# A change to a kernel

A Trainium2 kernel in raw Bass. Each change is traced through the code before it is run; then its result is given, and at the end why.

## The inputs

From the reference program:

~~~python
D_MODEL = 1024
BATCH = 1
SEQ = 256
DEPTH = 1
CHUNK = 64
N_LEFT_CHUNKS = 8
BAND = (N_LEFT_CHUNKS + 1) * CHUNK
ATT_HEADS = 8
HEAD_DIM = 64
ATT_WIDTH = ATT_HEADS * HEAD_DIM
MAX_REL = 128
SGU_BLOCK = 128
SGU_GROUPS = 8
SGU_WIDTH = 512
SGU_GROUP_DIM = SGU_WIDTH // SGU_GROUPS
IN_WIDTH = 3 * ATT_WIDTH + 2 * SGU_WIDTH
N_BRANCHES = 2
N_EXPERTS = 32
TOP_K = 4
D_EXPERT = D_MODEL
SWIGLU_LIMIT = 7.0
SWIGLU_ALPHA = 1.702
EXPERT_BLOCK = 256
N_MOD = 6
EPS = 1e-6
kernel_name = "hybrid_chunk_attn_gmlp_moe_block"
_drawn_inputs = setup_inputs
def setup_inputs(seed: int = 0) -> dict:
    key = jax.random.key(seed)
    ks = jax.random.split(key, 26)
    L, D = DEPTH, D_MODEL
    def nrm(k, shape, scale):
        return jax.random.normal(k, shape, jnp.float32) * scale
    return {
        "x": nrm(ks[0], (BATCH, SEQ, D), 1.0),
        "c": nrm(ks[1], (BATCH, D), 1.0),
        "w_ada": nrm(ks[2], (L, D, N_MOD * D), D ** -0.5),
        "b_ada": nrm(ks[3], (L, N_MOD * D), 0.02),
        "g_pre_mix": 1.0 + nrm(ks[4], (L, D), 0.05),
        "g_post_mix": 1.0 + nrm(ks[5], (L, D), 0.05),
        "w_in": nrm(ks[6], (L, D, IN_WIDTH), D ** -0.5),
        "rel_bias": nrm(ks[7], (L, ATT_HEADS, 2 * MAX_REL + 1), 0.5),
        "sgu_ln_g": 1.0 + nrm(ks[8], (L, SGU_WIDTH), 0.05),
        "sgu_ln_b": nrm(ks[9], (L, SGU_WIDTH), 0.02),
        "w_spatial": nrm(ks[10], (L, SGU_GROUPS, SGU_BLOCK, SGU_BLOCK), 0.5 * SGU_BLOCK ** -0.5),
        "b_spatial": 1.0 + nrm(ks[11], (L, SGU_GROUPS, SGU_BLOCK), 0.1),
        "w_branch_a": nrm(ks[12], (L, ATT_WIDTH, D), ATT_WIDTH ** -0.5),
        "w_branch_b": nrm(ks[13], (L, SGU_WIDTH, D), SGU_WIDTH ** -0.5),
        "w_gate": nrm(ks[14], (L, D, N_BRANCHES * D), D ** -0.5),
        "b_gate": nrm(ks[15], (L, N_BRANCHES * D), 0.02),
        "w_out": nrm(ks[16], (L, D, D), D ** -0.5),
        "g_pre_ffn": 1.0 + nrm(ks[17], (L, D), 0.05),
        "g_post_ffn": 1.0 + nrm(ks[18], (L, D), 0.05),
        "w_router": nrm(ks[19], (L, D, N_EXPERTS), D ** -0.5),
        "b_router": nrm(ks[20], (L, N_EXPERTS), 0.01),
        "w_gate_up": nrm(ks[21], (L, N_EXPERTS, D, 2 * D_EXPERT), D ** -0.5),
        "b_gate_up": nrm(ks[22], (L, N_EXPERTS, 2 * D_EXPERT), 0.02),
        "w_down": nrm(ks[23], (L, N_EXPERTS, D_EXPERT, D), D_EXPERT ** -0.5),
        "b_down": nrm(ks[24], (L, N_EXPERTS, D), 0.02),
    }
def setup_inputs(seed=0):
    import zlib
    import numpy as np
    out = dict(_drawn_inputs(seed))
    spreads = {}
    factors = {'b_gate': 4.127, 'b_gate_up': 6.096, 'b_down': 8.0, 'sgu_ln_g': 3.2, 'sgu_ln_b': 3.494}
    for name, (base, spread) in spreads.items():
        noise = np.random.default_rng([zlib.crc32(name.encode()), seed]).standard_normal(out[name].shape)
        drawn = base * np.exp(spread * noise) if base else spread * noise
        out[name] = __import__('jax').numpy.asarray(drawn.astype(out[name].dtype))
    for name, factor in factors.items():
        out[name] = (out[name] * factor).astype(out[name].dtype)
    return out
~~~

## The kernel

This version passes the check below. Parts that the changes do not touch are left out, as marked.

~~~python
from contextlib import ExitStack
import concourse.bass as bass
from concourse import mybir
ALU = mybir.AluOpType
ACT = mybir.ActivationFunctionType
F32 = mybir.dt.float32
I32 = mybir.dt.int32
BF16 = mybir.dt.bfloat16
AX = mybir.AxisListType
P = 128
TOK, D = 256, 1024
TT = TOK // P
KD = D // P
AW = 512
KA = AW // P
HEADS, HD = 8, 64
NREL = 257
GROUPS = 8
NMOD = 6
# ... lines 20 to 26 left out
LIMIT, ALPHA, EPS = 7.0, 1.702, 1e-6
NEG = -1e30
TAKEN, FILLER = -3e38, 3e38
RANK, COUNT = 2 * NEXP, 4 * NEXP
BW = 3 * P
PAGE = 4096
PAIR = 2 * P
RING = 5
PAGES = [("dve", "ada", 0, 0), ("dve", "ada", 0, 1), ("dve", "ada", 1, 0), ("dve", "ada", 1, 1)]
# ... lines 36 to 46 left out
def page_of(name, part=0, half=0):
    return [n for n, pg in enumerate(PAGES) if pg[1:] == (name, part, half)][0]
def consumed(n):
    who, name, i, _ = PAGES[n]
    if who == "dve":
        return "dve_page", sum(1 for pg in PAGES[:n + 1] if pg[0] == "dve")
    if name in ("ba", "bb"):
        return "branch", KD
# ... lines 55 to 61 stand in the diff
    with ExitStack() as ctx:
        def sb(name, shape, dt=F32):
            return ctx.enter_context(nc.sbuf_tensor(name, shape, dt))
        def psum(name, shape):
            return ctx.enter_context(nc.psum_tensor(name, shape, F32))
        def sem(name):
            return ctx.enter_context(nc.semaphore(name))
        arena = sb("arena", [P, 11 * PAGE])
        def page(n, cols=PAGE):
            return arena[:, n * PAGE:n * PAGE + cols]
        def part(start, cols):
            return arena[:, start:start + cols]
        at5 = 5 * PAGE
        x_hat = part(at5, TT * D).rearrange("p (t d) -> p t d", t=TT)
        vv = part(at5 + 2048, TT * AW).rearrange("p (t w) -> p t w", t=TT)
        ws = part(at5 + 3072, GROUPS * P).rearrange("p (g s) -> p g s", g=GROUPS)
        at6 = 6 * PAGE
        qT = part(at6, KA * TOK).rearrange("p (m t) -> p m t", m=KA)
        kT = part(at6 + 1024, KA * TOK).rearrange("p (m t) -> p m t", m=KA)
# ... lines 81 to 88 stand in the diff
        at8 = 8 * PAGE
        x_sb = part(at8, TT * D).rearrange("p (t d) -> p t d", t=TT)
        hT = part(at8 + 2048, KD * TOK).rearrange("p (k t) -> p k t", k=KD)
        mergedT = hT
        gates = part(at8 + 4096, 2 * KD * TOK).rearrange("p (m t) -> p m t", m=2 * KD)
        shift = part(at8 + 8192, D)
        scale = part(at8 + 9216, D)
# ... lines 96 to 101 left out
        mod_rows = part(at8 + 5376, P)[0:2 * KD, :]
# ... lines 103 to 108 left out
        acc = h_sb
        gain2 = sb("gain2", [P, D])
        ident = sb("ident", [P, P])
        ones = sb("ones", [P, P])
        iota = sb("iota", [P, TOK])
# ... lines 114 to 123 left out
        work = sb("work", [P, 3200])
        prob = work[:, 0:2 * BW].rearrange("p (b k) -> p b k", b=2)
        probT = work[:, 768:768 + BW]
        ln_g = work[:, 1152:1152 + AW]
        ln_b = work[:, 1664:1664 + AW]
        wr = work[:, 2176:2176 + KD * NEXP].rearrange("p (k e) -> p k e", k=KD)
        before = work[:, 2432:2432 + P]
        wr_shift = work[:, 2560:2560 + KD * NEXP].rearrange("p (k e) -> p k e", k=KD)
        scale_col = work[:, 2816:2816 + KD]
# ... lines 133 to 138 stand in the diff
        actT = work[:, 2176:2688]
        selgT = work[:, 896:1152].rearrange("p (t n) -> p t n", t=TT)
        y_sb = work[:, 1152:1664]
        hg = work[:, 1664:2176]
        glu = work[:, 1664:2176].rearrange("p (h n) -> p h n", h=2)
        lin = work[:, 2176:2688].rearrange("p (h n) -> p h n", h=2)
        sig = work[:, 2688:3200].rearrange("p (h n) -> p h n", h=2)
# ... lines 146 to 150 left out
        c_act = small[:, 0:8]
# ... lines 152 to 166 left out
        mix_gain = small[:, 136:144]
        ffn_gain = small[:, 144:152]
        mix_scale = small[:, 152:160]
        mix_shift = small[:, 160:168]
# ... lines 171 to 175 left out
        expert_rank = small[0:NEXP, 136:137]
        UP, TOKS, TURN = (0, 1), 2, 3
        pp = psum("pp", [P, 4, 512])
        po = psum("po", [P, 4, 512])
        bias_rows = nc.dram_tensor("bias_rows", [HEADS, BW], F32)
# ... lines 181 to 187 stand in the diff
        s_brow, s_bfill, s_brows, s_bias, s_bmask = (sem("s_brow"), sem("s_bfill"), sem("s_brows"),
# ... lines 189 to 195 stand in the diff
        s_ssx, s_xr, s_xhat, s_xT = sem("s_ssx"), sem("s_xr"), sem("s_xhat"), sem("s_xT")
        s_mixcol, s_hTa, s_hTv = sem("s_mixcol"), sem("s_hTa"), sem("s_hTv")
        s_proj, s_projev = sem("s_proj"), sem("s_projev")
        s_mv, s_lnsq, s_lnn, s_lng, s_lnd = sem("s_mv"), sem("s_lnsq"), sem("s_lnn"), sem("s_lng"), sem("s_lnd")
        s_sgu, s_yb = sem("s_sgu"), sem("s_yb")
# ... lines 201 to 238 left out
        def page_src(n):
            _, name, i, half = PAGES[n]
# ... lines 241 to 249 left out
        def page_k(n, k):
            cols = D if PAGES[n][1] in ("ada", "wo", "ba", "bb") else AW
            return page(n % RING)[:, k * cols:(k + 1) * cols]
        def page_landed(eng, n):
            eng.wait_ge(s_page[n % RING], 16 * (n // RING + 1))
        def page_free(eng, n):
            signal, count = consumed(n)
            eng.wait_ge({"dve_page": s_dve_page, "branch": s_br, "wo": s_wo, "proj": s_proj}[signal], count)
        def branch_bank(m):
            return pp[:, (m + 2) % 4, :]
        def xT_bank(k):
            return po[:, k // 2, (k % 2) * TOK:(k % 2 + 1) * TOK]
        block = ctx.enter_context(nc.Block())
        @block.sync
        def _(sp):
            def small_loads(n):
# ... lines 266 to 272 stand in the diff
                if n == 8:
                    sp.dma_start(gain1, g_post_mix[0:1, :].to_broadcast([P, D])).then_inc(s_gain[1], 16)
                if n == 10:
                    sp.dma_start(ln_g, sgu_ln_g[0:1, :].to_broadcast([P, AW])).then_inc(s_ln, 16)
                    sp.dma_start(ln_b, sgu_ln_b[0:1, :].to_broadcast([P, AW])).then_inc(s_ln, 16)
                    for r in range(2):
                        sp.dma_start(bsb[HD * r:HD * r + HD, :, :],
                                     bs_v[r:r + 1].to_broadcast([HD, KA, P])).then_inc(s_bs, 16)
                if n == 14:
                    sp.dma_start(scale, g_pre_ffn[0:1, :].to_broadcast([P, D])).then_inc(s_gain[2], 16)
# ... lines 283 to 292 left out
            for n in range(len(PAGES)):
# ... lines 294 to 303 left out
                    page_free(sp, n - RING)
                src = page_src(n)
                if n == 3:
                    sp.dma_start(page(n)[:, 0:2 * D].rearrange("p (k n) -> p k n", k=2),
# ... lines 308 to 313 stand in the diff
            def load_dlo(slot, e):
                sp.dma_start(dlo_w[slot].rearrange("p (g r) d -> p g (r d)", r=2),
                             dn_v[e, :, 0:2, :]).then_inc(s_dlo[slot], 16)
            def load_dhi(e):
# ... lines 318 to 322 left out
            sp.wait_ge(s_pv, HEADS)
# ... lines 324 to 372 left out
            for t in range(TT):
                for half in range(2):
                    sp.wait_ge(s_yo, 2 * t + half + 1)
                    cols = slice(half * 512, half * 512 + 512)
                    sp.dma_start(out_v[:, t, cols], y_out[:, t, cols]).then_inc(s_out, 16)
            sp.wait_ge(s_out, 32 * TT)
        @block.gpsimd
        def _(pool):
            g = nc.gpsimd
            g.memset(ident[:], 0.0).then_inc(s_pool, 1)
            g.memset(ones[:], 1.0).then_inc(s_pool, 1)
            g.memset(eps_col, EPS).then_inc(s_pool, 1)
# ... lines 385 to 394 stand in the diff
            g.iota(iota[:], pattern=[[1, TOK]], base=0, channel_multiplier=0,
                   allow_small_or_imprecise_dtypes=True).then_inc(s_const, 1)
            for group in range(4):
                pool.wait_ge(s_const, 3 + group)
                rows = bias_rows_of(group // 2, group % 2)
                g.tensor_copy(pick[rows, :, :], ident[rows, rows].rearrange("r (i a) -> r i a", a=1).to_broadcast(
                    [NBR, NBR, TB])).then_inc(s_const, 1)
# ... lines 402 to 416 stand in the diff
                g.tensor_tensor(vv[:, t, :], vv[:, t, :], ln_g, ALU.mult).then_inc(s_lng, 1)
                pool.wait_ge(s_lng, t + 1)
                g.tensor_tensor(vv[:, t, :], vv[:, t, :], ln_b, ALU.add).then_inc(s_lnd, 1)
            pool.wait_ge(s_mod_v, 3)
            pool.dma_start(gain2_dram[:, :], gain2[0:1, :]).then_inc(s_gspill, 16)
            for m in range(KD):
                pool.wait_ge(s_mg, m + 1)
                g.tensor_tensor(mergedT[:, m, :], gates[:, m, :], gates[:, KD + m, :],
# ... lines 425 to 431 stand in the diff
                   allow_small_or_imprecise_dtypes=True)
# ... lines 433 to 439 stand in the diff
            for t in range(TT):
                for half in range(2):
                    cols = slice(half * 512, half * 512 + 512)
                    pool.wait_ge(s_x1, 2 * t + half + 1)
                    g.tensor_tensor(h_sb[:, t, cols], x_sb[:, t, cols], scale[:, cols], ALU.mult).then_inc(s_hm, 1)
                for half in range(2):
                    cols = slice(half * 512, half * 512 + 512)
                    pool.wait_ge(s_hr, 2 * t + half + 1)
                    g.tensor_tensor(h_sb[:, t, cols], h_sb[:, t, cols], shift[:, cols], ALU.add).then_inc(s_h2, 1)
        @block.scalar
        def _(act):
# ... lines 451 to 454 left out
            act.dma_start(mod_rows, b_ada[:, 0:2 * D].rearrange("a (k p) -> (a k) p", p=P)).then_inc(s_modrows, 16)
            act.wait_ge(s_cact, 1)
# ... lines 457 to 464 left out
            act.wait_ge(s_pool, 3)
            a.activation(rms[:, 0:2], ssq[:, 0:2], ACT.Sqrt, scale=1.0 / D, bias=eps_col).then_inc(s_ssx, 1)
            act.wait_ge(s_xr, 1)
            for t in range(TT):
                a.activation(x_hat[:, t, :], x_sb[:, t, :], ACT.Copy, scale=rstd[:, t:t + 1]).then_inc(s_xhat, 1)
            bank = 0
            def evac(dst, func, n_banks=1, **kw):
                nonlocal bank
                act.wait_ge(s_proj, bank + 1)
                a.activation(dst, pp[:, bank % 4, :], func, **kw).then_inc(s_projev, 1)
# ... lines 475 to 487 stand in the diff
                evac(wsT[:, 4 * b:4 * b + 4, :].rearrange("p g t -> p (g t)"), ACT.Copy)
            for b in range(2):
                evac(heads(kT, b), ACT.Copy)
            for t in range(TT):
                evac(v_sb[:, t, :], ACT.Copy)
            def evac_col(col):
                nonlocal bank
                act.wait_ge(s_proj, bank + 1)
                a.copy(col, pp[:, bank % 4, 0:KD]).then_inc(s_projev, 1)
# ... lines 497 to 502 left out
            act.wait_ge(s_adasum, 4)
            a.copy(shift, po[:, 0:2, :].rearrange("p b n -> p (b n)")).then_inc(s_mod_a, 1)
            act.wait_ge(s_mv, TT)
            a.activation(rms[:, 2:4], meanvar[:, :, 1], ACT.Sqrt, bias=eps_col).then_inc(s_lnsq, 1)
# ... lines 507 to 513 left out
            for h in range(HEADS):
                if h == 6:
                    evac_col(scale_col)
                for i in range(2):
                    m = 2 * h + i
                    if i == 0:
                        act.wait_ge(s_proj, bank + 1)
                    ins = a.activation(gates[:, m, :], pp[:, bank % 4, i * TOK:(i + 1) * TOK], ACT.Sigmoid,
                                       bias=bg_col[:, m:m + 1])
                ins.then_inc(s_projev, 1)
                bank += 1
                act.wait_ge(s_pT, h + 1)
                a.copy(probT, po[:, 2, 0:BW]).then_inc(s_pTev, 1)
# ... lines 527 to 529 left out
            for t in range(TT):
                for half in range(2):
                    act.wait_ge(s_wo, 1 if t == 0 else 2 + half)
                    a.activation(squares[half], po[:, 2 * t + half, :], ACT.Square,
                                 scale=float(D) ** -0.5,
# ... lines 535 to 537 left out
                a.activation(rms[:, 4 + t:5 + t], ssq[:, 3 + 2 * t:4 + 2 * t], ACT.Sqrt,
                             bias=part_ms[:, t:t + 1]).then_inc(s_rms, 1)
                for half in range(2):
                    act.wait_ge(s_x1, 2 * t + half + 1)
                    cols = slice(half * 512, half * 512 + 512)
                    a.activation(squares[half], x_sb[:, t, cols], ACT.Square,
                                 scale=float(D) ** -0.5,
# ... lines 545 to 548 left out
                a.activation(rms[:, 6 + t:7 + t], ssq[:, 7 + 2 * t:8 + 2 * t], ACT.Sqrt,
                             bias=part_ms[:, 2 + t:3 + t]).then_inc(s_rms, 1)
                act.wait_ge(s_r2, t + 1)
                for half in range(2):
                    act.wait_ge(s_hm, 2 * t + half + 1)
                    cols = slice(half * 512, half * 512 + 512)
                    a.activation(h_sb[:, t, cols], h_sb[:, t, cols], ACT.Copy,
                                 scale=rstd[:, 6 + t:7 + t]).then_inc(s_hr, 1)
            a.preload_act_table(ACT.Exp)
            for t in range(TT):
                act.wait_ge(s_ngm, t + 1)
                a.activation(expo[:, t, :], logit[:, t, 0:NEXP], ACT.Exp, bias=r1[:, t:t + 1]).then_inc(s_ex, 1)
# ... lines 561 to 570 left out
            with act.Fori(0, NEXP) as e:
                nb = act.value_load(nblk_i[0:1, bass.ds(e, 1)], min_val=1, max_val=NBLK)
                wide = act.value_load(wide_i[0:1, bass.ds(e, 1)], min_val=0, max_val=NBLK)
                def block_of(m, it, halves):
# ... lines 575 to 577 left out
                    for hh in range(2):
                        act.wait_ge(s_glu, halves[hh])
                        a.activation(sig[:, hh, 0:w // 2], glu[:, hh, 0:w // 2], ACT.Sigmoid,
                                     scale=ALPHA).then_inc(s_sig, 1)
# ... lines 582 to 604 left out
            for t in range(TT):
# ... lines 606 to 612 left out
                a.activation(part_ms[:, 2 + t:3 + t], ssq[:, 8 + 2 * t:9 + 2 * t], ACT.Identity, scale=1.0 / D,
                             bias=eps_col).then_inc(s_act, 1)
                act.wait_ge(s_sqf, 2 * t + 2)
                act.wait_ge(s_act, TT + t + 1)
                a.activation(rms[:, t:t + 1], ssq[:, 9 + 2 * t:10 + 2 * t], ACT.Sqrt, scale=1.0 / D,
                             bias=part_ms[:, 2 + t:3 + t]).then_inc(s_ssf, 1)
        @block.vector
        def _(dve):
            v = nc.vector
            chain = 0
            def link(ins):
                nonlocal chain
                chain += 1
                ins.then_inc(s_dve, 1)
                dve.wait_ge(s_dve, chain)
            dve.wait_ge(s_cT, 1)
            v.tensor_copy(c_col, pp[:, 0, 0:KD]).then_inc(s_cact, 1)
            dve.wait_ge(s_csig, 1)
            v.tensor_tensor(c_act, c_col, c_sig, ALU.mult).then_inc(s_cact, 1)
            dve.wait_ge(s_cact, 2)
            def page_sum(n, half, ks):
                pg = page_of("ada", n, half)
                for k in ks:
                    kk = 4 * half + k
                    if pg == 3 and k == 0:
                        dve.wait_ge(s_split, 16)
                    elif k == ks[0] or (pg == 3 and k == 2):
                        page_landed(dve, pg)
                    if kk == 0:
                        link(v.tensor_scalar(acc[:, n % 2, :], page_k(pg, k), c_act[:, kk:kk + 1], None, ALU.mult))
                        for h in range(2 if n >= 2 else 0):
                            rows, cols = slice(32 * h, 32 * h + NMOD), slice(512 * h, 512 * h + 512)
                            ins = v.scalar_tensor_tensor(out=acc[rows, n % 2, cols], in0=bm[h],
                                                         scalar=ident[rows, 32 * h + n:32 * h + n + 1],
                                                         in1=acc[rows, n % 2, cols], op0=ALU.mult, op1=ALU.add)
                        if n >= 2:
                            link(ins)
                        continue
                    ins = v.scalar_tensor_tensor(out=acc[:, n % 2, :], in0=page_k(pg, k), scalar=c_act[:, kk:kk + 1],
                                                 in1=acc[:, n % 2, :], op0=ALU.mult, op1=ALU.add)
                    if k < 3:
                        link(ins)
                    else:
                        ins.then_inc(s_dve_page, 1)
                        dve.wait_ge(s_dve_page, consumed(pg)[1])
            def modulation(n):
                dve.wait_ge(s_bm, 32)
                dve.wait_ge(s_adasum, n - 1)
# ... lines 661 to 666 left out
            page_sum(0, 0, range(4))
            page_sum(0, 1, range(4))
            dve.wait_ge(s_colT, 1)
            v.tensor_copy(bg_col, pp[:, 1, 0:2 * KD])
            v.tensor_copy(mix_gain, pp[:, 1, 2 * KD:3 * KD])
            v.tensor_copy(ffn_gain, pp[:, 1, 3 * KD:4 * KD]).then_inc(s_cols, 1)
# ... lines 673 to 687 stand in the diff
            dve.wait_ge(s_adasum, 3)
# ... lines 689 to 695 stand in the diff
            dve.wait_ge(s_lnsq, 1)
            link(v.reciprocal(rstd[:, 2:4], rms[:, 2:4]))
            for t in range(TT):
                v.tensor_scalar(vv[:, t, :], vv[:, t, :], meanvar[:, t, 0:1], rstd[:, 2 + t:3 + t],
                                ALU.subtract, ALU.mult).then_inc(s_lnn, 1)
            def scores_bias(h):
                dve.wait_ge(s_bmask, 1)
# ... lines 703 to 710 stand in the diff
            def normalise(h):
                dve.wait_ge(s_exp, h + 1)
                link(v.reciprocal(prc[:, h % 2, :], psm[:, h % 2, :]))
                v.tensor_scalar(prob[:, h % 2, 0:P], prob[:, h % 2, 0:P], prc[:, h % 2, 0:1], None, ALU.mult)
                v.tensor_scalar(prob[:, h % 2, P:BW], prob[:, h % 2, P:BW], prc[:, h % 2, 1:2], None,
                                ALU.mult).then_inc(s_prob, 1)
            def heads_out(m):
                dve.wait_ge(s_pv, 2 * m + 2)
# ... lines 719 to 725 stand in the diff
                dst = prob[:, 1, 0:TOK]
                link(v.tensor_tensor(dst.rearrange("p (b t) -> p b t", b=TT), src,
                                     bsb[:, m:m + 1, :].to_broadcast([P, TT, P]), ALU.add))
                v.tensor_tensor(ybT[:, m, :], ybT[:, m, :], dst, ALU.mult).then_inc(s_yb, 1)
                dve.wait_ge(s_yb, m + 1)
            for h in range(HEADS):
                if h + 1 < HEADS:
                    scores_bias(h + 1)
                normalise(h)
                if h >= 2 and h % 2 == 0:
                    heads_out(h // 2 - 1)
                n, half = 4 + h // 4, h // 2 % 2
                if h % 4 == 0:
                    dve.wait_ge(s_adasum, n - 1)
# ... lines 740 to 746 stand in the diff
            link(v.tensor_tensor(wr_shift, wr, over_experts(shift_col), ALU.mult))
            v.tensor_reduce(wr_shift_sum, wr_shift.rearrange("p k e -> p e k"), AX.X, ALU.add)
            v.tensor_tensor(wr, wr, over_experts(scale_col), ALU.mult).then_inc(s_wr2, 1)
            dve.wait_ge(s_adasum, 5)
            dve.wait_ge(s_gain[2], 16)
            v.scalar_tensor_tensor(out=scale, in0=flat2(mod_bank(4)), scalar=1.0, in1=scale,
                                   op0=ALU.add, op1=ALU.mult).then_inc(s_mod_v, 1)
            dve.wait_ge(s_adasum, 6)
            dve.wait_ge(s_gain[3], 16)
            v.tensor_tensor(gain2[:], gain2[:], flat2(mod_bank(5)), ALU.mult).then_inc(s_mod_v, 1)
            v.memset(y_sb, 0.0).then_inc(s_zero, 1)
            v.memset(selgT, 0.0).then_inc(s_zero, 1)
            for m in range(KD):
                dve.wait_ge(s_br, m + 1)
                v.tensor_tensor(gates[:, m, :], branch_bank(m)[:, 0:TOK], gates[:, m, :], ALU.mult)
                v.tensor_tensor(gates[:, KD + m, :], branch_bank(m)[:, TOK:2 * TOK], gates[:, KD + m, :],
                                ALU.mult).then_inc(s_mg, 1)
            def weigh(t, half):
                cols = slice(half * 512, half * 512 + 512)
                dve.wait_ge(s_sqh, 2 * t + half + 1)
                v.tensor_tensor(h_sb[:, t, cols], po[:, 2 * t + half, :], gain1[:, cols], ALU.mult).then_inc(s_ug, 1)
            def first_part(t, which, first, signal):
                dve.wait_ge(signal, 2 * t + 1)
                v.tensor_scalar(part_ms[:, 2 * which + t:2 * which + t + 1], ssq[:, first + 2 * t:first + 1 + 2 * t], EPS,
                                None, ALU.add).then_inc(s_part, 1)
# ... lines 772 to 775 left out
            def residual(t):
                link(rstd_of(t, 0))
                dve.wait_ge(s_ug, 2 * t + 2)
                for half in range(2):
                    cols = slice(half * 512, half * 512 + 512)
                    v.scalar_tensor_tensor(out=x_sb[:, t, cols], in0=h_sb[:, t, cols], scalar=rstd[:, 4 + t:5 + t],
                                           in1=x_sb[:, t, cols], op0=ALU.mult, op1=ALU.add).then_inc(s_x1, 1)
# ... lines 783 to 790 left out
            def choose(t):
# ... lines 792 to 795 left out
                v.tensor_scalar(r1[:, t:t + 1], top8[:, t, 0:1], -1.0, None, ALU.mult).then_inc(s_ngm, 1)
                link(v.memset(top8[:, t, TOPK:8], FILLER))
                link(v.match_replace(untaken[:, t, :], top8[:, t, :], logit[:, t, :], TAKEN))
                v.tensor_tensor(chosen[:, t, :], untaken[:, t, 0:NEXP], logit[:, t, 0:NEXP],
                                ALU.not_equal).then_inc(s_chosen, 1)
# ... lines 801 to 819 left out
            for t in range(TT):
                ins = v.tensor_scalar(gate_tab[:, t, :], expo[:, t, :], r1[:, 6 + t:7 + t], None, ALU.mult)
# ... lines 822 to 829 left out
            for w in range(2):
                ins = v.tensor_reduce(nblk_f[:, w, :], over.rearrange("p e (m w) -> p e m w", w=2)[:, :, :, 1 - w],
# ... lines 832 to 845 left out
            def block_of(m, it, halves):
# ... lines 847 to 849 left out
                for hh in range(2):
# ... lines 851 to 857 left out
                    v.scalar_tensor_tensor(out=x_lin, in0=x_lin, scalar=1.0, in1=x_glu, op0=ALU.add,
                                           op1=ALU.mult).then_inc(s_tmp, 1)
                    dve.wait_ge(s_tmp, n)
                    dve.wait_ge(s_sig, n)
                    v.tensor_tensor(x_sig, x_lin, x_sig, ALU.mult).then_inc(s_actv, 1)
            def select(places, e):
                dve.wait_ge(s_tabs, 1)
                for t in range(TT):
                    ins = v.tensor_scalar(sel[:, t, :], places, rank[:, t, e], None, ALU.is_equal)
                ins.then_inc(s_sel, 1)
                for t in range(TT):
                    for c in range(2):
                        ins = v.tensor_scalar(selg[:, t, c, :], places, rank[:, t, e], gate_tab[:, t, e], ALU.is_equal,
                                              ALU.mult)
                ins.then_inc(s_selg, 1)
# ... lines 873 to 905 left out
            for t in range(TT):
                dve.wait_ge(s_fin, t + 1)
                v.tensor_tensor(y_out[:, t, 512:D], po[:, 2 * t + 1, :], gain2[:, 512:D], ALU.mult).then_inc(s_uf, 1)
                dve.wait_ge(s_sqf, 2 * t + 1)
                v.tensor_tensor(y_out[:, t, 0:512], po[:, 2 * t, :], gain2[:, 0:512], ALU.mult).then_inc(s_uf, 1)
            for t in range(TT):
# ... lines 912 to 914 left out
                for half in range(2):
                    cols = slice(half * 512, half * 512 + 512)
                    v.scalar_tensor_tensor(out=y_out[:, t, cols], in0=y_out[:, t, cols], scalar=rstd[:, t:t + 1],
                                           in1=x1_back[:, t, cols], op0=ALU.mult, op1=ALU.add).then_inc(s_yo, 1)
        @block.tensor
        def _(pe):
            t_ = nc.tensor
            pe.wait_ge(s_const, 1)
            pe.wait_ge(s_c, 16)
            t_.transpose(pp[:, 0, 0:KD], c_rows, ident[0:KD, 0:KD]).then_inc(s_cT, 1)
            pe.wait_ge(s_colrows, 64)
            t_.transpose(pp[:, 1, 0:4 * KD], col_rows, ident[0:4 * KD, 0:4 * KD]).then_inc(s_colT, 1)
            bank = 0
            def next_bank():
                nonlocal bank
                if bank >= 4:
# ... lines 931 to 969 stand in the diff
                    mm = t_.matmul(po[:, 2 * (1 - n % 2) + half, :], ones[:], acc[:, n % 2, half * 512:(half + 1) * 512],
                                   start=True, stop=True)
                mm.then_inc(s_adasum, 1)
            def modulation_column(n):
                pe.wait_ge(s_dve_page, 2 * n + 2)
                ps = next_bank()
                for j in range(KD):
                    mm = t_.matmul(ps[:, j:j + 1], acc[:, n % 2, j * P:(j + 1) * P], ones[:, 0:1], start=True, stop=True)
# ... lines 978 to 991 stand in the diff
            def page_rows(name):
                pg = page_of(name)
                page_landed(pe, pg)
                for t in range(TT):
                    ps = next_bank()
                    for k in range(KD):
                        mm = t_.matmul(ps, hT[:, k, t * P:(t + 1) * P], page_k(pg, k), start=(k == 0),
                                       stop=(k == KD - 1))
                    mm.then_inc(s_proj, 1)
            page_T("q")
            pe.wait_ge(s_ws, 16)
            for b in range(2):
# ... lines 1004 to 1006 left out
                mm.then_inc(s_proj, 1)
# ... lines 1008 to 1014 left out
            def spatial():
# ... lines 1016 to 1018 left out
                for m in range(KA):
                    for r in range(2):
                        for b in range(TT):
                            g = 2 * m + r
                            col = (m % 2) * TOK + b * P
                            mm = t_.matmul(po[HD * r:HD * r + HD, 2 + m // 2, col:col + P],
                                           vv[:, b, g * HD:(g + 1) * HD], wsT[:, g, :], start=True, stop=True)
                    if m % 2:
                        mm.then_inc(s_sgu, 1)
# ... lines 1028 to 1034 stand in the diff
                t_.matmul(po[:, h % 2, 0:P], qT[r:r + HD, m, 0:P], kT[r:r + HD, m, 0:P], start=True, stop=True)
                t_.matmul(po[:, h % 2, P:BW], qT[r:r + HD, m, P:TOK], kT[r:r + HD, m, :], start=True,
                          stop=True).then_inc(s_score, 1)
            scores(0)
            scores(1)
            def gate_group(n):
                pg = page_of("gate", n // 2)
# ... lines 1042 to 1049 left out
                mm.then_inc(s_proj, 1)
            def branch(m, name, src):
                if m >= 4:
                    pe.wait_ge(s_mg, m - 3)
                else:
                    pe.wait_ge(s_projev, bank - 3 + m)
# ... lines 1056 to 1098 left out
            pe.wait_ge(s_soft, HEADS)
# ... lines 1100 to 1139 left out
            for k in range(KD):
# ... lines 1141 to 1143 left out
                if k == 1:
                    pe.wait_ge(s_wr2, 1)
                    t_.matmul(pp[:, 3, NEXP:2 * NEXP], ones[:], wr_shift_sum, start=True, stop=True,
                              skip_group_check=True).then_inc(s_rconst, 1)
# ... lines 1148 to 1151 left out
            t_.matmul(pp[:, 2, RANK:RANK + NEXP], before, chosen[:, 0, :], start=True, stop=True,
                      skip_group_check=True).then_inc(s_gfree, 2)
# ... lines 1154 to 1165 left out
            for col, table in ((RANK + NEXP, before), (COUNT, ones[:])):
                mm = t_.matmul(pp[:, 2, col:col + NEXP], table, chosen[:, 1, :], start=False, stop=True,
                               skip_group_check=True)
# ... lines 1169 to 1184 left out
            def block_of(m, it, halves, slot, landed, dhi_landed):
# ... lines 1186 to 1198 left out
                for j in range(tiles):
                    for hh in range(2):
                        rows = bias_rows_of(slot, hh)
                        r, cols = half_of(j, hh)
                        t_.matmul(pp[j * m:(j + 1) * m, UP[hh], 0:w].rearrange("p (s f) -> p s f", s=2),
                                  pick[rows, r, 0:m], bgu[rows, :, cols], start=True, stop=False,
                                  skip_group_check=True)
# ... lines 1206 to 1217 left out
                for k in range(KD):
# ... lines 1219 to 1222 left out
                    at = (k % q) * P + (k // q) * m
                    for hh in range(2):
                        for j in range(tiles):
                            r, cols = half_of(j, hh)
# ... lines 1227 to 1300 left out
~~~

## The check

Each version is built for the chip and then run in the instruction-level simulator with its race detector on. The run must end, and the outputs must be finite and agree with the reference within bounds. A version can fail by a data race, a semaphore race, a deadlock, NaN or inf, wrong values, a read of memory that it has not written, or a refusal by the build. The simulator fills memory that was never written with NaN and refuses most reads of bytes that still belong to an earlier tile.

## Change 1, to the kernel above

~~~diff
--- before.py
+++ after.py
@@ -55,7 +55,7 @@
     if name == "wo":
         return "wo", TT + 1
     turns = {"q": 0, "gate": 3 + i // 3}.get(name, 2)
-    return "proj", 4 + 2 * sum(1 for pg in PAGES[:n + 1] if pg[0] == "pe") + turns
+    return "proj", 2 * sum(1 for pg in PAGES[:n + 1] if pg[0] == "pe") + turns
 def block_program(nc, x, c, w_ada, b_ada, g_pre_mix, g_post_mix, w_in, rel_rev, sgu_ln_g, sgu_ln_b,
                   w_spatial, b_spatial, w_branch_a, w_branch_b, w_gate, b_gate, w_out, g_pre_ffn,
                   g_post_ffn, w_router, b_router, w_gate_up, b_gate_up, w_down, b_down, out):
@@ -81,8 +81,6 @@
         v_sb = part(at6 + 2048, TT * AW).rearrange("p (t w) -> p t w", t=TT)
         wsT = part(at6 + 3072, GROUPS * P).rearrange("p (g t) -> p g t", g=GROUPS)
         at7 = 7 * PAGE
-        bias_up = part(at6, HEADS * TOK).rearrange("p (h k) -> p h k", h=HEADS)
-        flip = part(at6 + 2048, P)
         bias = part(at7, HEADS * TOK).rearrange("p (h k) -> p h k", h=HEADS)
         ybT = part(at7 + 2048, KA * TOK).rearrange("p (m t) -> p m t", m=KA)
         bsb = part(at7 + 3072, KA * P).rearrange("p (m t) -> p m t", m=KA)
@@ -133,6 +131,7 @@
         shift_col = work[:, 2824:2824 + KD]
         squares = [work[:, 1664:2176], work[:, 2688:3200]]
         brow = work[0:HEADS, 0:BW]
+        brow_back = work[0:HEADS, BW:2 * BW]
         sel = work[:, 0:128].rearrange("p (t j) -> p t j", t=TT)
         selg = work[:, 128:384].rearrange("p (t c j) -> p t c j", t=TT, c=2)
         hgT = work[:, 384:896]
@@ -181,7 +180,7 @@
         gain2_dram = nc.dram_tensor("gain2_dram", [1, D], F32)
         x1_dram = nc.dram_tensor("x1_dram", [P, TT, D], F32)
         s_page = [sem(f"s_page{i}") for i in range(RING)]
-        s_dve_page, s_split = sem("s_dve_page"), sem("s_split")
+        s_dve_page, s_split, s_qsplit = sem("s_dve_page"), sem("s_split"), sem("s_qsplit")
         s_x, s_c, s_ws, s_bm = sem("s_x"), sem("s_c"), sem("s_ws"), sem("s_bm")
         s_modrows, s_colrows, s_colT, s_cols = sem("s_modrows"), sem("s_colrows"), sem("s_colT"), sem("s_cols")
         s_ln, s_bs, s_wr = sem("s_ln"), sem("s_bs"), sem("s_wr")
@@ -189,7 +188,7 @@
                                                      sem("s_bias"), sem("s_bmask"))
         s_gain = [sem(f"s_gain{i}") for i in range(4)]
         s_gspill, s_places, s_gback = sem("s_gspill"), sem("s_places"), sem("s_gback")
-        s_const, s_pool, s_flip = sem("s_const"), sem("s_pool"), sem("s_flip")
+        s_const, s_pool, s_colsum, s_acc = sem("s_const"), sem("s_pool"), sem("s_colsum"), sem("s_acc")
         s_cT, s_csig, s_cact = sem("s_cT"), sem("s_csig"), sem("s_cact")
         s_adasum, s_mod_a, s_mod_v = sem("s_adasum"), sem("s_mod_a"), sem("s_mod_v")
         s_wsm = sem("s_wsm")
@@ -266,7 +265,7 @@
                 if n == 0:
                     sp.dma_start(c_rows, c.rearrange("a (k p) -> (a k) p", p=P)).then_inc(s_c, 16)
                     sp.dma_start(brow[:, P - 1:BW], rel_rev[0]).then_inc(s_brow, 16)
-                if n == 2:
+                if n == 3:
                     sp.dma_start(x_sb, x_v).then_inc(s_x, 16)
                 if n == 6:
                     sp.dma_start(ws, w_spatial[0].rearrange("g t s -> t g s")).then_inc(s_ws, 16)
@@ -308,6 +307,12 @@
                                  src[:, 0:2, :]).then_inc(s_split, 16)
                     sp.dma_start(page(n)[:, 2 * D:4 * D].rearrange("p (k n) -> p k n", k=2),
                                  src[:, 2:4, :]).then_inc(s_page[n], 16)
+                    continue
+                if n == page_of("q"):
+                    for half, signal in enumerate((s_qsplit, s_page[n])):
+                        cols = slice(half * TOK, (half + 1) * TOK)
+                        sp.dma_start(page(n).rearrange("p (k n) -> p k n", k=KD)[:, :, cols],
+                                     src[:, :, cols]).then_inc(signal, 16)
                     continue
                 sp.dma_start(page(n % RING).rearrange("p (k n) -> p k n", k=src.shape[1]),
                              src).then_inc(s_page[n % RING], 16)
@@ -385,10 +390,6 @@
             pool.wait_ge(s_pool, 3)
             g.affine_select(out=ident[:], in_=ident[:], compare_op=ALU.not_equal, fill=1.0, base=0,
                             pattern=[[-1, P]], channel_multiplier=1).then_inc(s_const, 1)
-            g.memset(flip, 0.0).then_inc(s_pool, 1)
-            pool.wait_ge(s_pool, 4)
-            g.affine_select(out=flip, in_=flip, compare_op=ALU.not_equal, fill=1.0, base=1 - P,
-                            pattern=[[1, P]], channel_multiplier=1).then_inc(s_flip, 1)
             g.iota(tabs[:, 2, :], pattern=[[1, NEXP]], base=0, channel_multiplier=0)
             g.affine_select(out=before, in_=ones[:], compare_op=ALU.is_gt, fill=0.0, base=0,
                             pattern=[[1, P]], channel_multiplier=-1).then_inc(s_const, 1)
@@ -402,15 +403,19 @@
             pool.wait_ge(s_brow, 16)
             g.tensor_copy(brow[:, 0:P - 1], brow[:, P - 1:P].to_broadcast([HEADS, P - 1])).then_inc(s_bfill, 1)
             pool.wait_ge(s_bfill, 1)
-            pool.dma_start(bias_rows[:, :], brow).then_inc(s_brows, 16)
+            g.tensor_copy(brow_back[:, 0:BW - 1], brow[:, 0:BW - 1][:, ::-1]).then_inc(s_bfill, 1)
+            g.memset(brow_back[:, BW - 1:BW], 0.0).then_inc(s_bfill, 1)
+            pool.wait_ge(s_bfill, 3)
+            pool.dma_start(bias_rows[:, :], brow_back).then_inc(s_brows, 16)
             pool.wait_ge(s_brows, 16)
+            pool.wait_ge(s_proj, 1)
             window = bass.AP(bias_rows, 0, [[1, P], [BW, HEADS], [1, TOK]])
-            pool.dma_start(bias_up, window).then_inc(s_bias, 16)
-            pool.wait_ge(s_projev, 8)
+            pool.dma_start(bias, window).then_inc(s_bias, 16)
+            pool.wait_ge(s_projev, 4)
             g.affine_select(out=wsT, in_=wsT, compare_op=ALU.is_ge, fill=0.0, base=0,
                             pattern=[[0, GROUPS], [1, P]], channel_multiplier=-1).then_inc(s_wsm, 1)
-            pool.wait_ge(s_projev, 4)
-            g.memset(bias[0:HD, :, TOK - HD:TOK], NEG).then_inc(s_bmask, 1)
+            pool.wait_ge(s_bias, 16)
+            g.memset(bias[0:HD, :, 0:HD], NEG).then_inc(s_bmask, 1)
             for t in range(TT):
                 pool.wait_ge(s_lnn, t + 1)
                 pool.wait_ge(s_ln, 32)
@@ -425,7 +430,7 @@
                                 ALU.add).then_inc(s_merged, 1)
             pool.wait_ge(s_gspill, 16)
             g.memset(grids, -1.0).then_inc(s_pool, 1)
-            pool.wait_ge(s_pool, 5)
+            pool.wait_ge(s_pool, 4)
             g.iota(key_add, pattern=[[-1, NEXP]], base=NEXP - 1, channel_multiplier=0,
                    allow_small_or_imprecise_dtypes=True).then_inc(s_pool, 1)
             g.iota(values[:, 2, :], pattern=[[1, NEXP]], base=0, channel_multiplier=0,
@@ -433,7 +438,7 @@
             for j in range(4):
                 g.iota(place_rank[:, j:4 * RUN:4], pattern=[[1, RUN]], base=FIXED + RUN_RANK[j],
                        channel_multiplier=0, allow_small_or_imprecise_dtypes=True)
-            pool.wait_ge(s_pool, 6)
+            pool.wait_ge(s_pool, 5)
             for e in range(FIXED):
                 ins = g.memset(key_add[:, e:e + 1], 1e4 * (FIXED - e))
             ins.then_inc(s_places, 1)
@@ -475,13 +480,10 @@
                 bank += 1
             def heads(buf, b):
                 return buf[:, 2 * b:2 * b + 2, :].rearrange("p m t -> p (m t)")
-            for b in range(4):
-                if b == 3:
-                    act.wait_ge(s_mixcol, 1)
-                    for k in range(KD // 2):
-                        a.activation(hT[:, k, :], xT_bank(k), ACT.Identity, scale=mix_scale[:, k:k + 1],
-                                     bias=mix_shift[:, k:k + 1]).then_inc(s_hTa, 1)
-                evac(bias[:, 2 * b:2 * b + 2, :].rearrange("p h k -> p (h k)"), ACT.Copy)
+            for k in (0, 1, 2, 3, 6, 7):
+                act.wait_ge(s_mixcol, 1 if k < KD // 2 else 2)
+                a.activation(hT[:, k, :], xT_bank(k), ACT.Identity, scale=mix_scale[:, k:k + 1],
+                             bias=mix_shift[:, k:k + 1]).then_inc(s_hTa, 1)
             for b in range(2):
                 evac(heads(qT, b), ACT.Copy, scale=float(HD) ** -0.5)
             for b in range(2):
@@ -673,15 +675,33 @@
             dve.wait_ge(s_ssx, 1)
             v.reciprocal(rstd[:, 0:2], rms[:, 0:2]).then_inc(s_xr, 1)
             page_sum(1, 0, range(4))
-            page_sum(1, 1, range(4))
+            last = page_of("ada", 1, 1)
+            for k in range(4):
+                if k == 0:
+                    dve.wait_ge(s_split, 16)
+                if k == 2:
+                    page_landed(dve, last)
+                for c_half in range(2):
+                    cols = slice(c_half * 512, c_half * 512 + 512)
+                    ins = v.scalar_tensor_tensor(out=acc[:, 1, cols], in0=page_k(last, k)[:, cols],
+                                                 scalar=c_act[:, 4 + k:5 + k], in1=acc[:, 1, cols],
+                                                 op0=ALU.mult, op1=ALU.add)
+                    if k < 3:
+                        link(ins)
+                    elif c_half == 0:
+                        ins.then_inc(s_acc, 1)
+                    else:
+                        ins.then_inc(s_dve_page, 1)
             dve.wait_ge(s_cols, 1)
-            dve.wait_ge(s_adasum, 2)
-            v.scalar_tensor_tensor(out=mix_scale, in0=pp[:, 3, KD:2 * KD], scalar=1.0, in1=mix_gain,
-                                   op0=ALU.add, op1=ALU.mult)
-            v.tensor_copy(mix_shift, pp[:, 3, 0:KD]).then_inc(s_mixcol, 1)
-            dve.wait_ge(s_mixcol, 1)
+            for c_half in range(2):
+                ks = slice(4 * c_half, 4 * c_half + 4)
+                dve.wait_ge(s_colsum, c_half + 1)
+                v.scalar_tensor_tensor(out=mix_scale[:, ks], in0=pp[:, 3 - c_half, 4:8], scalar=1.0,
+                                       in1=mix_gain[:, ks], op0=ALU.add, op1=ALU.mult)
+                v.tensor_copy(mix_shift[:, ks], pp[:, 3 - c_half, 0:4]).then_inc(s_mixcol, 1)
+            dve.wait_ge(s_mixcol, 2)
             dve.wait_ge(s_xT, 1)
-            for k in range(KD // 2, KD):
+            for k in (4, 5):
                 v.tensor_scalar(hT[:, k, :], xT_bank(k), mix_scale[:, k:k + 1], mix_shift[:, k:k + 1],
                                 ALU.mult, ALU.add).then_inc(s_hTv, 1)
             modulation(2)
@@ -689,7 +709,7 @@
             dve.wait_ge(s_gain[1], 16)
             v.tensor_tensor(gain1, gain1, flat2(mod_bank(2)), ALU.mult).then_inc(s_mod_v, 1)
             modulation(3)
-            dve.wait_ge(s_projev, 14)
+            dve.wait_ge(s_projev, 10)
             for t in range(TT):
                 link(v.bn_stats(stats[:, t, :], vv[:, t, :]))
                 v.bn_aggr(meanvar[:, t, :], stats[:, t, :]).then_inc(s_mv, 1)
@@ -703,8 +723,8 @@
                 dve.wait_ge(s_score, h + 1)
                 if h >= 2:
                     dve.wait_ge(s_pT, h - 1)
-                v.tensor_tensor(prob[:, h % 2, 0:P], po[:, h % 2, 0:P], bias[:, h, P:TOK], ALU.add)
-                link(v.tensor_tensor(prob[:, h % 2, P:BW], po[:, h % 2, P:BW], bias[:, h, :], ALU.add))
+                v.tensor_tensor(prob[:, h % 2, 0:P], po[:, h % 2, 0:P], bias[:, h, 0:P][:, ::-1], ALU.add)
+                link(v.tensor_tensor(prob[:, h % 2, P:BW], po[:, h % 2, P:BW], bias[:, h, :][:, ::-1], ALU.add))
                 v.tensor_reduce(nmax[:, h % 2, 0:1], prob[:, h % 2, 0:P], AX.X, ALU.max, negate=True)
                 v.tensor_reduce(nmax[:, h % 2, 1:2], prob[:, h % 2, P:BW], AX.X, ALU.max,
                                 negate=True).then_inc(s_soft, 1)
@@ -719,7 +739,7 @@
                 v.tensor_copy(yaT[:, m, :], po[:, 3, 0:TOK]).then_inc(s_ya, 1)
             scores_bias(0)
             dve.wait_ge(s_bs, 32)
-            dve.wait_ge(s_projev, 16)
+            dve.wait_ge(s_projev, 12)
             for m in range(KA):
                 dve.wait_ge(s_sgu, m // 2 + 1)
                 src = po[:, 2 + m // 2, (m % 2) * TOK:(m % 2 + 1) * TOK].rearrange("p (b t) -> p b t", b=TT)
@@ -740,7 +760,7 @@
                 page_sum(n, half, range(2 * (h % 2), 2 * (h % 2) + 2))
             heads_out(KA - 1)
             dve.wait_ge(s_wr, 32)
-            dve.wait_ge(s_projev, 24)
+            dve.wait_ge(s_projev, 20)
             link(v.scalar_tensor_tensor(out=scale_col, in0=scale_col, scalar=1.0, in1=ffn_gain, op0=ALU.add, op1=ALU.mult))
             def over_experts(col):
                 return col.rearrange("p (k a) -> p k a", a=1).to_broadcast([P, KD, NEXP])
@@ -931,39 +951,39 @@
                     pe.wait_ge(s_projev, bank - 3)
                 bank += 1
                 return pp[:, (bank - 1) % 4, :]
-            def column_sums(n, at, stop=False):
-                for j in range(KD):
-                    mm = t_.matmul(at[:, j:j + 1], acc[:, n % 2, j * P:(j + 1) * P], ones[:, 0:1], start=False,
-                                   stop=stop and j == KD - 1, skip_group_check=True)
+            def column_sums(n, c_half, stop=False):
+                for j in range(4):
+                    mm = t_.matmul(pp[:, 3 - c_half, 4 * n + j:4 * n + j + 1],
+                                   acc[:, n % 2, (4 * c_half + j) * P:(4 * c_half + j + 1) * P], ones[:, 0:1], start=False,
+                                   stop=stop and j == 3, skip_group_check=True)
                 return mm
-            def flip_heads(b):
-                pe.wait_ge(s_flip, 1)
-                pe.wait_ge(s_bias, 16)
-                t_.matmul(next_bank(), flip, bias_up[:, 2 * b:2 * b + 2, :].rearrange("p h k -> p (h k)"), start=True,
-                          stop=True).then_inc(s_proj, 1)
             pe.wait_ge(s_modrows, 16)
-            t_.matmul(pp[:, 3, 0:2 * KD], mod_rows, ident[0:2 * KD, 0:2 * KD], start=True, stop=False,
-                      skip_group_check=True)
+            for c_half in range(2):
+                t_.matmul(pp[:, 3 - c_half, 0:8].rearrange("p (n j) -> p n j", n=2), mod_rows,
+                          ident[0:2 * KD, 0:2 * KD].rearrange("p (n j) -> p n j", n=2)[:, :, 4 * c_half:4 * c_half + 4],
+                          start=True, stop=False, skip_group_check=True)
             pe.wait_ge(s_pool, 2)
             pe.wait_ge(s_dve_page, 2)
-            column_sums(0, pp[:, 3, 0:KD]).then_inc(s_adasum, 1)
+            column_sums(0, 0).then_inc(s_adasum, 1)
+            column_sums(0, 1).then_inc(s_adasum, 1)
+            pe.wait_ge(s_cact, 1)
+            pe.wait_ge(s_const, 3)
+            def spin(n):
+                for _ in range(n):
+                    t_.matmul(pp[:, 0, :], ident[:].bitcast(BF16)[:, 0:P], iota[:].bitcast(BF16), start=True, stop=True,
+                              skip_group_check=True)
+            spin(4)
             for t in range(TT):
                 pe.wait_ge(s_xhat, t + 1)
                 for k in range(KD):
                     mm = t_.transpose(xT_bank(k)[:, t * P:(t + 1) * P], x_hat[:, t, k * P:(k + 1) * P], ident[:])
             mm.then_inc(s_xT, 1)
-            pe.wait_ge(s_cact, 1)
+            spin(6)
+            pe.wait_ge(s_acc, 1)
+            column_sums(1, 0, stop=True).then_inc(s_colsum, 1)
+            pe.wait_ge(s_dve_page, 4)
+            column_sums(1, 1, stop=True).then_inc(s_colsum, 1)
             pe.wait_ge(s_cols, 1)
-            for b in range(3):
-                flip_heads(b)
-            pe.wait_ge(s_const, 3)
-            for _ in range(16):
-                t_.matmul(pp[:, 3, 2 * KD:2 * KD + TOK], ident[:].bitcast(BF16)[:, 0:P], iota[:].bitcast(BF16)[:, 0:TOK],
-                          start=False, stop=False, skip_group_check=True)
-            pe.wait_ge(s_dve_page, 4)
-            column_sums(1, pp[:, 3, KD:2 * KD], stop=True).then_inc(s_adasum, 1)
-            pe.wait_ge(s_mixcol, 1)
-            flip_heads(3)
             def modulation_sum(n):
                 pe.wait_ge(s_dve_page, 2 * n + 2)
                 for half in range(2):
@@ -978,14 +998,21 @@
                 mm.then_inc(s_proj, 1)
             def page_T(name):
                 pg = page_of(name)
-                page_landed(pe, pg)
+                if name == "q":
+                    pe.wait_ge(s_qsplit, 16)
+                else:
+                    page_landed(pe, pg)
                 for b in range(2):
+                    if name == "q" and b:
+                        page_landed(pe, pg)
                     ps = next_bank()
                     for i in range(2):
                         m = 2 * b + i
                         for k in range(KD):
                             if name == "q" and m == 0:
-                                pe.wait_ge(s_hTa if k < KD // 2 else s_hTv, k % (KD // 2) + 1)
+                                signal, count = {4: (s_hTv, 1), 5: (s_hTv, 2), 6: (s_hTa, 5), 7: (s_hTa, 6)}.get(
+                                    k, (s_hTa, k + 1))
+                                pe.wait_ge(signal, count)
                             mm = t_.matmul(ps[:, i * TOK:(i + 1) * TOK], page_k(pg, k)[:, m * P:(m + 1) * P],
                                            hT[:, k, :], start=(k == 0), stop=(k == KD - 1))
                     mm.then_inc(s_proj, 1)
@@ -1028,7 +1055,7 @@
             def scores(h):
                 m, r = h // 2, HD * (h % 2)
                 if h == 0:
-                    pe.wait_ge(s_projev, 10)
+                    pe.wait_ge(s_projev, 6)
                     pe.wait_ge(s_mod_a, 1)
                 if h >= 2:
                     pe.wait_ge(s_soft, h - 1)
~~~

### Trace

1. The diff, hunk by hunk.
 - `consumed`: "proj" counts drop by 4.
 - `bias_up` and `flip` (arena page 6) go; `brow_back` = `work[0:8, 384:768]` arrives.
 - Semaphores: `s_qsplit`, `s_colsum` and `s_acc` come in, `s_flip` goes out.
 - SP: the `x_sb` load moves from n=2 to n=3; page q loads as two column halves.
 - Pool: the flip construction goes; `brow` is reversed into `brow_back`, spilled, and windowed straight into `bias` after `s_proj` 1. The mask becomes columns 0:64, and the `s_pool` waits become 4 and 5.
 - ACT: four bias evacuations go; `hT` k = 0,1,2,3,6,7 are done there.
 - DVE: the last ada page is summed in column halves; mix columns are read from pp banks 3 and 2; `hT` k = 4,5; bias is read reversed; `s_projev` waits fall by 4.
 - PE: `column_sums` per half, `spin` into pp bank 0, no flips, new q waits, `s_projev` 6.

2. Proj and projev counts. Four flips gave four `s_proj` and four `s_projev` increments. q is page 4 and the first PE page, so `consumed` gives 2·1+0 = 2, which is both q groups. On ACT: q makes 1–2, wsT 3–4, kT 5–6, v 7–8. Pool's wait before masking wsT is 4, and the wait in `scores` is 6. The 14→10, 16→12 and 24→20 waits shift by the same four. `next_bank` and `evac` count relative to `bank`, and both start at 0. These agree.

3. `s_pool`. ident, ones and eps make 3. The flip memset was the fourth, so grids is now 4 and `key_add` is 5. The waits 4 and 5 match.

4. Bias values. Before, `bias[p,h,k]` = brow[127−p+k]. Now `brow_back[j]` = brow[382−j] for j = 0..382, and column 383 is 0. The window gives `bias[p,h,k]` = brow[382−p−k], with maximum index 127+255 = 382, inside the row and never touching column 383. Read reversed over 256, position u takes k = 255−u: brow[127−p+u], equal to the old value. For the first block, `bias[:, h, 0:P][:, ::-1]` at u takes k = 127−u: brow[255−p+u], equal to the old `bias[:, h, P:TOK]`. Old mask columns 192:256 map to k = 0:64. The values are the same. Step −1 is a unit step in the Trainium skill's VectorE rules, so a backward pattern is a legal operand.

5. Are the brow bytes written and ordered? The `brow` tail comes by DMA (`s_brow` 16), and the head fill sets `s_bfill` 1, which is waited. The reversed copy and the memset of column 383 are disjoint and make 3, waited before the spill. The spill covers 384 columns, all written. `s_brows` 16 is waited before the window read. Could DVE overwrite `brow_back` through `prob[:,1,:]` too early? The first `prob` write follows `dve.wait_ge(s_bmask, 1)`, which Pool raises after `s_brows`. Closed. Left-out aliases in `work` cannot be inspected.

6. Bias buffer. The DMA writes `bias`, Pool waits `s_bias` 16, memsets, and raises `s_bmask`; DVE reads after it. Does `pool.wait_ge(s_proj, 1)` close a cycle? The first q group needs `hT`, the q half, and earlier Pool work (ident, ones, iota), all issued before this wait. No cycle in printed lines. The old ACT evacuations wrote `bias` after `s_cols`; the new write follows the first projection, which PE issues after waiting `s_cols`, so an earlier reader is no worse protected.

7. Mix columns in PSUM. For c_half 0, identity columns {0..3, 8..11} go to pp[:,3,0:8]; for c_half 1, {4..7, 12..15} go to pp[:,2,0:8]. Columns 0:4 are shift and 4:8 scale. `column_sums(n, c_half)` adds at 4n+j from acc columns (4·c_half+j)·128. n=0 lands on shift and n=1 on scale, as DVE reads them. Each bank has one start=True matmul that sets the bits of columns 0:8; every later one has start=False and adds. `spin` clears bits only in bank 0, since the zero region is one bank by the Trainium skill's PSUM page.

8. Bank collisions. DVE reads bank 3 after `s_colsum` 1 while PE writes bank 2 with `column_sums(1, 1)`: different banks. DVE reads bank 2 after `s_colsum` 2. `spin` writes bank 0 after `s_cact` 1, when DVE has copied `c_col`. Bank 1 is next written by the second q group, after `s_cols`.

9. Who protects bank 2 at its reuse? The third `next_bank()` returns bank 2 with no `s_projev` wait, because bank < 4. The old explicit `pe.wait_ge(s_mixcol, 1)` is gone. PE's q group waits `s_hTv` 1 at k=4, and DVE raises that only after `dve.wait_ge(s_mixcol, 2)`, which follows both mix reads. Banks 2 and 3 are therefore free. Closed by `pe.wait_ge(signal, count)`.

10. `acc` halves. At k=3, DVE finishes columns 0:512 with `s_acc` 1 and then 512:1024 with `s_dve_page` 4. PE reads 0:512 after `s_acc` and the rest after `s_dve_page` 4. k=0..2 links both halves, so each read of `acc` sees its predecessor. `c_act[:, 4+k]` and the `s_split`/page waits repeat what `page_sum` did for page 3.

11. `s_adasum` now reaches 2 before `column_sums(1, ...)`. Can `modulation(3)`, which waits for 2, overwrite `acc[:, 1]` too early? DVE has already passed `s_colsum` 2, so both reads of `acc[:, 1]` are done. For `modulation(2)`, wait 1 comes before `column_sums(0, 1)` has finished, but that sum precedes `s_colsum` 2 on PE, where matmuls complete in program order. `modulation_sum(2)` still gives 3.

12. `hT` producers. ACT order 0,1,2,3,6,7 gives `s_hTa` 1..6, and DVE gives `s_hTv` 1,2. The PE map is k<4 → k+1, 4→(hTv,1), 5→(hTv,2), 6→5, 7→6. All match. ACT reads po banks 0, 1, 3; DVE reads bank 2: no shared bank. ACT has no `s_xT` wait, but `s_mixcol` 1 follows `s_colsum` 1, issued on PE after the transposes. ACT reads mix columns 0:4 while DVE writes 4:8: disjoint. `modulation_sum` later writes po after PE saw `s_hTa` 6 and, through `s_dve_page` 6, DVE's k=4,5 reads.

13. `spin` operands. `iota[:].bitcast(BF16)` is 512 columns, output 512 fp32, one bank. Both tensors are written by `s_const` 3, and the bit patterns are finite small numbers, 1.0 or 0. The result is overwritten by the q group in PE order.

14. Page q. Columns 0:256 raise `s_qsplit`, and 256:512 raise `s_page[4]` to 16. b=0 uses m = 0,1 (columns 0:256); b=1 runs `page_landed`, 16·(4//5+1) = 16. Slot 4 is next filled as page 9 after `s_proj` 2, and its target 32 still holds. The x load at n=3 sits ahead of pages that need no release, so nothing waits in a circle.

15. Forecast. No step ends in a fault. The riskiest access is the unguarded reuse of pp bank 2, closed through `s_hTv` behind `dve.wait_ge(s_mixcol, 2)`; next is the reversed bias, equal index by index. The remaining risk is in left-out counts and aliases. A pass is expected.

Verdict before the run: it passes the check (chance of passing: 88 in 100).

### Result

The version passed the check.

## Why change 1 passed

A near version deadlocked:

~~~text
DeadlockException: Deadlock detected!
simulate(): machine quiescent with 17 timeline(s) still parked — deadlock:
  Core 0: PE waits for DVE, DVE waits for PE.
  The program has branches, so an instruction said to be still to come may never run.
  Core 0: PE is stuck at I-1682 (EventSemaphore, just before kernel.py:997): s_dve_page (Sem105) is 6 and must be >= 8. DVE 
~~~

From that version to this one:

~~~diff
--- before.py
+++ after.py
@@ -965,5 +965,5 @@
             pe.wait_ge(s_pool, 2)
             pe.wait_ge(s_dve_page, 2)
-            column_sums(0, 0)
+            column_sums(0, 0).then_inc(s_adasum, 1)
             column_sums(0, 1).then_inc(s_adasum, 1)
             pe.wait_ge(s_cact, 1)
~~~

The place that could most easily have broken is the count of `s_adasum`. The old code raised it once after `column_sums(0, ...)` and once after `column_sums(1, ...)`. The second increment now goes to `s_colsum`, yet DVE's later waits keep their numbers. The passing version raises it on both `column_sums(0, 0)` and `column_sums(0, 1)`, so it reads 2 beforehand and `modulation_sum(2)` makes it 3, as `dve.wait_ge(s_adasum, 3)` requires.

The near version lacks the first increment. The count is then 1, and `modulation_sum(2)` brings it only to 2. DVE likely stops at `dve.wait_ge(s_adasum, 3)`; the message is cut before it names DVE's wait. By then the pages of n = 0, 1 and 2 are summed, which is `s_dve_page` 6. PE's `pe.wait_ge(s_dve_page, 2 * n + 2)` for n = 3 needs 8, as the message prints for I-1682, likely in `modulation_column`.

The deciding rule comes from the code: every signal that a later threshold on its counter still needs must be replaced when it is taken off, or that threshold lowered, or its wait moved to another semaphore or dropped. Raising it early is safe for `acc[:, 1]`, because DVE has passed `dve.wait_ge(s_colsum, c_half + 1)` for both halves before `modulation(3)`.

On a chip. No chip run of this version is shown, and a pass in the simulator leaves that open.

The trace in hindsight. The forecast was right. Step 11 decided it: it counts `s_adasum` 2, then 3 after `modulation_sum(2)`, and shows `acc` safe through `s_colsum` 2. It did not say that two increments on n = 0 were needed, nor what losing one would do. Step 13 is loose to the point of false in "finite small numbers, 1.0 or 0": that holds for `ident`, while `iota` holds 0 to 255, whose upper halves as BF16 reach 255. Finiteness stands. Steps 5 and 6 left aliases in `work` and earlier users of page 7 to left-out lines; the pass settles these for the simulated run only.

To carry over. When a change moves a signal from one semaphore to a new one, recount the old semaphore up to each later fixed threshold, and check that any replacement increment given earlier still leaves the guarded buffer protected by another wait.
